# A change to a kernel

A Trainium2 kernel in Tile. Each change is traced through the code before it is run; then its result is given, and at the end why.

## The inputs

From the reference program:

~~~python
D_MODEL = 1024
BATCH = 1
SEQ = 256
DEPTH = 2
N_MEM = 256
HEAD_DIM = 64
ROT_DIM = HEAD_DIM // 4
ROPE_THETA = 500000.0
EPS = 1e-6
NEG_INF = -1e30
N_MIXERS = 3
A_HEADS = D_MODEL // HEAD_DIM
A_WIDTH = A_HEADS * HEAD_DIM
A_PATTERNS = ((128, 1), (512, 4), (2048, 16))
A_BLOCK = 64
B_HEADS = D_MODEL // (2 * HEAD_DIM)
B_WIDTH = B_HEADS * 2 * HEAD_DIM
B_QBLOCK = 128
C_HEADS = D_MODEL // HEAD_DIM
C_KV_HEADS = max(1, C_HEADS // 8)
C_GROUP = C_HEADS // C_KV_HEADS
C_Q_WIDTH = C_HEADS * HEAD_DIM
C_KV_WIDTH = C_KV_HEADS * HEAD_DIM
C_RADIUS = 128
C_BLOCK = 128
X_HEADS = 4
X_HEAD_DIM = D_MODEL // X_HEADS
_FF_RAW = -(-8 * D_MODEL // 3)
D_FF = -(-_FF_RAW // 256) * 256
N_A = len(range(0, DEPTH, N_MIXERS))
N_B = len(range(1, DEPTH, N_MIXERS))
N_C = len(range(2, DEPTH, N_MIXERS))
N_META = 16
DN_HEADS = 4
DN_DK = 128
DN_DV = 128
DN_KEY = DN_HEADS * DN_DK
DN_VAL = DN_HEADS * DN_DV
CONV_W = 4
CHUNK = 64
SA_HEADS = 8
SA_DH = 64
SA_W = SA_HEADS * SA_DH
def setup_inputs(seed=0):
    out = dict(first_inputs(seed))
    for name, value in second_inputs(seed + 1).items():
        if name != "x":
            out[name + "_2"] = value
    return out
def setup_inputs(seed=0):
    import zlib
    import numpy as np
    out = dict(_drawn_inputs(seed))
    spreads = {}
    factors = {'b_lam_q1': 5.668, 'dn_norm_g_2': 6.242, 'b_grp_2': 8.0, 'b_rtr_2': 4.083}
    for name, (base, spread) in spreads.items():
        noise = np.random.default_rng([zlib.crc32(name.encode()), seed]).standard_normal(out[name].shape)
        drawn = base * np.exp(spread * noise) if base else spread * noise
        out[name] = __import__('jax').numpy.asarray(drawn.astype(out[name].dtype))
    for name, factor in factors.items():
        out[name] = (out[name] * factor).astype(out[name].dtype)
    return out
~~~

## The kernel

This version passes the check below. Parts that the changes do not touch are left out, as marked.

~~~python
import contextlib
import itertools
import math
import numpy as np
import concourse.bass as bass
from concourse import mybir
F32 = mybir.dt.float32
F32R = mybir.dt.float32r
BF16 = mybir.dt.bfloat16
I32 = mybir.dt.int32
AF = mybir.ActivationFunctionType
ALU = mybir.AluOpType
AX = mybir.AxisListType
PSUM = bass.MemoryType.PSUM
D = 1024
S = 256
# ... lines 17 to 22 left out
def bcast_dram(ap, parts=128):
# ... lines 24 to 42 left out
        self.tc, self.nc, self.I = tc, nc, I
# ... lines 44 to 53 left out
    def turn(self, out, x, ident):
        self.nc.tensor.transpose(out, x, ident)
# ... lines 56 to 58 left out
    def copy(self, out, in_, scale=None):
# ... lines 60 to 74 left out
            x = self.act.tile([128, 2 * n, 512], F32R, name="hi" + tag, tag=tag)
            out += [x[:, 2 * i:2 * i + 2, :] for i in range(n)]
        return out
    def split(self, src, shape, g=None, hi=None):
# ... lines 79 to 81 left out
        lo = self.spl.tile(shape, F32R, name="wlo", tag="wlo")
# ... lines 83 to 96 left out
    def parts(self, w, c0, n, g=None, held=()):
        his = self.held(held if HELD else ())
        wv = w.rearrange("(k p) f -> p k f", p=128)
        got = {}
        def part(q):
            if q not in got:
                b = slice(2 * q, 2 * q + 2)
                raw = self.raw.tile([128, 2, n], F32, name="raw", tag="raw")
                self.nc.sync.dma_start(raw, wv[:, b, c0:c0 + n])
                got[q] = self.split(raw, [128, 2, n], None if g is None else g[:, b], his[q] if his else None)
            return got[q]
        return part
    def quarter(self, part, q, KB, ps, xh, xl):
        hi, lo = part(q)
# ... lines 111 to 115 left out
        part = self.parts(w, c0, n, g)
# ... lines 117 to 127 left out
        parts = [self.parts(w, c0, n, g, () if i else held) for i, c0 in enumerate(cs)]
# ... lines 129 to 150 left out
        nc.scalar.activation(junk, x, AF.Square, accum_out=ss)
# ... lines 152 to 154 left out
        hi = self.xp.tile([128, 8, 128], F32R, name="xTh", tag="xTh")
        lo = self.xp.tile([128, 8, 128], F32R, name="xTl", tag="xTl")
# ... lines 157 to 179 left out
        g = self.scr.tile([128, D], F32, name="gb", tag="gb", bufs=1)
# ... lines 181 to 188 left out
        nc.scalar.activation(junk, y, AF.Square, accum_out=st["ss"][:, half:half + 1])
# ... lines 190 to 200 left out
        st = [{}, {}]
# ... lines 202 to 223 left out
    nc, I = c.nc, c.I
    pos_i = c.cst.tile([128, 2], I32, name="pos_i")
    pos = c.cst.tile([128, 2], F32, name="pos")
# ... lines 227 to 260 left out
    tmp = c.cst.tile([128, 2, 8], F32, name="rtmp")
# ... lines 262 to 270 left out
    sh = [128, 8, 8]
# ... lines 272 to 306 left out
    st = {}
# ... lines 308 to 342 left out
    def turn(u, st):
        pt = c.pa.tile([128, 4, 128], F32, name="psP", tag="a")
        for i in range(2):
            for kt in range(2):
                c.turn(pt[:, 2 * i + kt, :], st["P"][:, i, kt * 128:(kt + 1) * 128], c.ident)
        st["PT"] = c.scr.tile([128, 4, 128], F32, name="PT", tag="PT", bufs=3)
        c.copy(st["PT"], pt)
# ... lines 350 to 373 left out
    nc, I = c.nc, c.I
    lam_init = 0.8 - 0.6 * math.exp(-0.3 * 1)
    lv = c.act.tile([128, 4, 64], F32, name="lv", tag="o0")
    for i, nm in enumerate(("b_lam_q1", "b_lam_k1", "b_lam_q2", "b_lam_k2")):
# ... lines 378 to 418 left out
    def turn(u, st):
        pt = c.pa.tile([128, 4, 128], F32, name="psP", tag="a")
        for i in range(2):
            for kt in range(2):
                c.turn(pt[:, 2 * i + kt, :], st["P"][:, i, kt * 128:(kt + 1) * 128], c.ident)
        st["PT"] = c.scr.tile([128, 4, 128], F32, name="PT", tag="PT", bufs=3)
        c.copy(st["PT"], pt)
# ... lines 426 to 450 left out
    nc, I = c.nc, c.I
# ... lines 452 to 476 left out
def cross(c, i, kv, gpost):
    nc, I = c.nc, c.I
# ... lines 479 to 482 left out
        tmp = c.scr.tile([128, 512], F32, name="qtmp", tag="qtmp", bufs=2)
        c.copy(tmp, ps, scale=r16[t])
# ... lines 485 to 488 left out
    def scores(u, st):
        t, hp = u
        P = st["P"] = c.scr.tile([128, 2, S], F32, name="P", tag="P", bufs=3)
# ... lines 492 to 499 left out
        nc.vector.tensor_reduce(m, ps, axis=AX.X, op=ALU.max, negate=True)
# ... lines 501 to 503 left out
    def turn(u, st):
        pt = c.pa.tile([128, 4, 128], F32, name="psP", tag="a")
        for j in range(2):
            for kt in range(2):
                c.turn(pt[:, 2 * j + kt, :], st["P"][:, j, kt * 128:(kt + 1) * 128], c.ident)
        st["PT"] = c.scr.tile([128, 4, 128], F32, name="PT", tag="PT", bufs=3)
        c.copy(st["PT"], pt)
# ... lines 511 to 525 left out
def ffn(c, i, gpost):
    nc, I = c.nc, c.I
# ... lines 528 to 532 left out
    NJ = DFF // 256
    post = [{}, {}]
    def down(js, hTs):
        ws = []
        for j in js:
            ws.append([])
            for half in range(2):
                raw = c.raw.tile([128, 2, 512], F32, name="raw", tag="raw")
                nc.sync.dma_start(raw, wd[:, 2 * j:2 * j + 2, half * 512:(half + 1) * 512])
                ws[-1].append(c.split(raw, [128, 2, 512]))
        last = js[-1] == NJ - 1
        order = [(half, t) for half in range(2) for t in range(2)]
        if last:
            order = [(half, t) for t in range(2) for half in range(2)]
        for half, t in order:
            for j, w, hT in zip(js, ws, hTs):
                for b in range(2):
                    c.mm3(ys[t][half], hT[0][:, b, t * 128:(t + 1) * 128], hT[1][:, b, t * 128:(t + 1) * 128],
                          w[half][0][:, b, :], w[half][1][:, b, :], j == 0 and b == 0, j == NJ - 1 and b == 1)
            if last:
                with c.tc.high_priority(PRIO):
                    c.post_half(ys[t][half], gpost, post[t], half)
                    if half:
                        c.post_end(t, post[t])
    def quarters(j, held=()):
        his = c.held(held if HELD else ())
        got = {}
        def part(q):
            if q not in got:
                b = slice(2 * q, 2 * q + 2)
                raw = c.raw.tile([128, 2, 512], F32, name="raw", tag="raw")
                nc.sync.dma_start(raw[:, :, 0:256], wgu[:, b, j * 256:(j + 1) * 256])
                nc.sync.dma_start(raw[:, :, 256:512], wgu[:, b, DFF + j * 256:DFF + (j + 1) * 256])
                got[q] = c.split(raw, [128, 2, 512], gin[:, b], his[q] if his else None)
            return got[q]
        return part
    def up(j, gu, part, q, t):
        c.quarter(part, q, 8, gu[t], *xT[t])
    def act(gu):
        hh = c.scr.tile([128, 2, 256], F32, name="hh", tag="P", bufs=3)
        for t in range(2):
            sg = c.scr.tile([128, 256], F32, name="sg", tag="sg", bufs=2)
            nc.scalar.activation(sg, gu[t][:, 0:256], AF.Silu, scale=rs[t])
            nc.vector.scalar_tensor_tensor(hh[:, t, :], gu[t][:, 256:512], rs[t], sg, op0=ALU.mult, op1=ALU.mult)
        pt = c.pa.tile([128, 2, S], F32, name="psh", tag="a")
        for t in range(2):
            for b in range(2):
                c.turn(pt[:, b, t * 128:(t + 1) * 128], hh[:, t, b * 128:(b + 1) * 128], c.ident)
        hTh = c.scr.tile([128, 2, S], F32R, name="hTh", tag="PT", bufs=3)
        hTl = c.scr.tile([128, 2, S], F32R, name="hTl", tag="hTl", bufs=2)
        nc.scalar.copy(hTh, pt)
        nc.vector.tensor_sub(hTl, pt, hTh.bitcast(F32))
        return hTh, hTl
    hTs = {}
    first = [[None, None] for _ in range(2)]
    parts = [quarters(0, ("qT", "kT")), quarters(1, ("mkT", "mv0", "mv1"))]
    for t, q in staggered(8):
        j, q = q // 4, q % 4
        if q == 0:
            first[j][t] = c.pa.tile([128, 512], F32, name="psgu", tag="a")
# ... lines 593 to 596 left out
    for j in range(2, NJ):
        gu = [c.pa.tile([128, 512], F32, name="psgu", tag="a") for _ in range(2)]
        part = quarters(j)
# ... lines 600 to 606 left out
def block1(c, dump=None):
    tc, nc, I = c.tc, c.nc, c.I
    with (
        tc.tile_pool(name="xp", bufs=4) as xp,
        tc.tile_pool(name="scr", bufs=2) as scr, tc.tile_pool(name="pa", bufs=4, space=PSUM) as pa,
        tc.tile_pool(name="py", bufs=4, space=PSUM) as py, tc.tile_pool(name="c1", bufs=1) as cst,
    ):
        c.xp, c.scr, c.pa, c.py, c.cst = xp, scr, pa, py, cst
# ... lines 615 to 620 left out
        for n, nm in enumerate(("mem_pre_g", "mem_kv_g", "ffn_pre_g")):
# ... lines 622 to 650 left out
def consts():
    i = np.arange(S)
    d = np.abs(i[:, None] - i[None, :])
    cnt = (d <= 64).astype(np.int32) + ((d % 4 == 0) & (d <= 256)) + ((d % 16 == 0) & (d <= 1024))
    lnc = np.where(cnt > 0, np.log(np.maximum(cnt, 1)), NEG).astype(np.float32)
    inv = (np.float32(500000.0) ** (-np.arange(0, 16, 2, dtype=np.float32) / 16)).astype(np.float32)
    return {"k_lnc": lnc, "k_invf": np.tile(inv, (128, 1)).astype(np.float32), "k_ident": np.eye(128, dtype=np.float32)}
NM = 16
W = S + NM
# ... lines 660 to 666 left out
def consts2(extra=None):
    p = np.arange(128)[:, None]
    j, i64 = p % 64, np.arange(64)[None, :]
    parts = {}
# ... lines 671 to 692 left out
class Area:
# ... lines 694 to 702 left out
    def at(self, o, shape):
        n = int(np.prod(shape[1:]))
        a, t = next((a, t) for a, b, t in self.t if a <= o < b)
        x = t[0:shape[0], o - a:o - a + n]
        return x if len(shape) == 2 else x.rearrange("p (a b) -> p a b", b=shape[2])
    def get(self, tag, shape):
        o, size, n = self.PLACES[tag]
        i = self.n.get(tag, 0)
# ... lines 711 to 717 stand in the diff
        self.G = 4 * len(tiles)
        self.parts = bases[-1] + n
        self.t0, self.t1 = tiles[0], tiles[-1] + 1
    def groups(self):
        for ti, t in enumerate(self.tiles):
# ... lines 723 to 728 left out
class Mixer2:
    def __init__(self, c, l, last):
        self.c, self.l, self.last = c, l, last
        self.k = c.k
        self.have = set()
        self.tiles = [0, 1] if last else [0, 1, 2]
# ... lines 735 to 738 left out
        while not all(n in self.have for n in names):
            yield WAIT
    def plan(self):
        out = [("small", 0, self.ev_small)]
        where = {"k": (512, self.ev_conv), "q": (0, self.ev_conv), "v": (1024, self.ev_conv),
                 "iq": (3592, self.ev_rope), "sq": (2056, self.ev_rope), "sk": (2568, self.ev_rope),
                 "sv": (3080, self.ev_copy), "z": (1536, self.ev_copy)}
        for nm in ORDER:
# ... lines 747 to 749 left out
    def wsplit(self, src):
        c, nc = self.c, self.c.nc
        hi = c.spl.tile([128, 8, 128], F32R, name="whi", tag="whi")
        lo = c.spl.tile([128, 8, 128], F32R, name="wlo", tag="wlo")
# ... lines 754 to 775 left out
    def projections(self):
# ... lines 777 to 783 left out
        for i, (nm, c0, ev) in enumerate(plan):
            split(i)
            hi, lo = splits.pop(i)
# ... lines 787 to 812 left out
        nc.scalar.activation(o, ps, AF.Copy, scale=cw[:, 36 + blk:37 + blk])
# ... lines 814 to 832 left out
        nc.scalar.activation(x, ps, AF.Copy, scale=1.0 if nm == "sk" else 0.125)
# ... lines 834 to 852 left out
        self.gates = c.gates[:, :, self.l, :]
# ... lines 854 to 884 left out
        for B in (BX, BM):
# ... lines 886 to 888 left out
                nc.tensor.matmul(pg[b:b + n, 0, B.t0:B.t1, :], k("U")[b:b + n, 0:n], g, start=True, stop=True)
# ... lines 890 to 893 left out
        for B in (BX, BM):
# ... lines 895 to 909 left out
        for B in (BX, BM):
# ... lines 911 to 932 left out
    def mat(self, B, tag="mat"):
        c, sh = self.c, [B.parts, B.G, B.n]
        if B is BX:
            return c.ar.get(tag + "64", sh)
        return c.mat.tile(sh, F32, name=tag + "16", tag=tag, bufs=8 if tag == "mat" else 1)
# ... lines 938 to 964 left out
        n, G, P = B.n, B.G, B.parts
        gv = lambda v: v[0:P, B.t0:B.t1, :].rearrange("p t h -> p (t h)")[:, :, None].to_broadcast([P, G, n])
        I64 = k("I64")[0:P, None, 0:n].to_broadcast([P, G, n])
# ... lines 968 to 980 left out
        n, G, P = B.n, B.G, B.parts
        FL = yield from self.factors(B, pool)
        bc = lambda m: m[0:P, None, 0:n].to_broadcast([P, G, n])
# ... lines 984 to 989 left out
        TT, T = self.mat(B), self.mat(B)
        nc.vector.tensor_mul(TT, LT, bc(k("L1")))
        nc.vector.tensor_sub(TT, bc(k("I64")), TT)
# ... lines 993 to 1000 left out
            nc.tensor.matmul(pt[b:b + n, g, :], TT[b:b + n, g, :], k("I64")[b:b + n, 0:n],
                             start=True, stop=True, skip_group_check=True)
# ... lines 1003 to 1034 left out
        n, G, P = B.n, B.G, B.parts
# ... lines 1036 to 1045 left out
        n, G = B.n, B.G
# ... lines 1047 to 1069 left out
        sc = c.sm.tile([128, 2, 3, 4], F32, name="ksc", tag="ksc")
# ... lines 1071 to 1184 left out
            on = c.tmp.tile([128, 4, 128], F32, name="on", tag="t2")
# ... lines 1186 to 1227 left out
    def index(self, t):
        c, nc, k = self.c, self.c.nc, self.k
        nk = NM + 128 * (t + 1)
        c0 = COL[t][0]
        acc = c.ar.get("acc", [128, W])
        for b in range(4):
            pss = [c.pB.tile([128, W], F32, name="psi", tag="a") for _ in range(2)]
            for j in range(2):
                nc.tensor.matmul(pss[j][:, 0:nk], self.iqT[64 * j:64 * j + 64, b, c0:c0 + 128],
                                 self.ikT[64 * j:64 * j + 64, 0:nk], start=True, stop=True)
            for j in range(2):
                h = 2 * b + j
                r = c.ar.get("rel", [128, W])
                nc.scalar.activation(r[:, 0:nk], pss[j][:, 0:nk], AF.Relu)
                if h == 0:
                    nc.vector.tensor_scalar(acc[:, 0:nk], r[:, 0:nk], self.iw[:, t, 0:1], None, op0=ALU.mult)
                else:
                    nc.vector.scalar_tensor_tensor(acc[:, 0:nk], r[:, 0:nk], self.iw[:, t, h:h + 1], acc[:, 0:nk],
                                                   op0=ALU.mult, op1=ALU.add)
            yield
        nc.vector.tensor_add(acc[:, nk - 128:nk], acc[:, nk - 128:nk], k("caus"))
        m8 = c.sm.tile([128, 8], F32, name="m8", tag="m8", bufs=2)
        for i in range(8):
            nc.vector.max(m8, acc[:, 0:nk])
            nc.vector.match_replace(out=acc[:, 0:nk], in_to_replace=m8, in_values=acc[:, 0:nk], imm_value=-3e38)
            if i % 2:
                yield
        nc.vector.tensor_scalar(acc[:, 0:nk], acc[:, 0:nk], -2e38, NEG, op0=ALU.is_gt, op1=ALU.mult)
        nc.vector.tensor_add(acc[:, nk - 128:nk], acc[:, nk - 128:nk], k("caus"))
        return acc
# ... lines 1258 to 1261 left out
        mx = c.sm.tile([128, 8], F32, name="dmx", tag="dmx", bufs=2)
# ... lines 1263 to 1322 left out
    def attend_meta(self):
        c, nc, k = self.c, self.c.nc, self.k
        sh = [NM, 4, NM]
        den = c.sm.tile([128, 8], F32, name="dden", tag="dden", bufs=2)
        mx = c.sm.tile([128, 8], F32, name="dmx", tag="dmx", bufs=2)
        Pm = c.tmp.tile([128, 8, NM], F32, name="Pm", tag="Pm", bufs=2)
        hv = lambda x, j: x[0:NM].rearrange("p (b j) -> p j b", j=2)[:, j, :]
        for j in range(2):
# ... lines 1331 to 1334 left out
            P = Pm[0:NM].rearrange("p (b j) k -> p j b k", j=2)[:, j]
# ... lines 1336 to 1345 left out
    def transposed(self):
# ... lines 1347 to 1350 left out
        for t in (0, 1, 2) if self.l else (0, 2, 1):
# ... lines 1352 to 1355 left out
            for k0 in ((0,) if t == 2 else (0, 4)):
# ... lines 1357 to 1361 left out
                hi, lo = (x[:, k0:k0 + kn, c0:c0 + n] for x in c.xT)
                nc.scalar.copy(hi, ps)
                nc.vector.tensor_sub(lo, ps, hi.bitcast(F32))
    def transposed_side(self):
# ... lines 1366 to 1374 left out
        hi, lo = (x[:, :, 0:NM] for x in c.xT)
# ... lines 1376 to 1422 left out
    def w_mms(self, ps, t, kb0, hi, lo):
        c0, n = COL[t]
        for j in range(2):
            kb = kb0 + j
            self.c.mm3(ps[0:n], self.mixT[0][:, kb, c0:c0 + n], self.mixT[1][:, kb, c0:c0 + n], hi[:, j, :], lo[:, j, :],
                       kb == 4, kb == 3)
    def w_first(self):
# ... lines 1430 to 1432 left out
        for half in range(2):
            yield from self.need("kv")
            parts = self.w_slab(half, 1)
# ... lines 1436 to 1443 left out
    def out(self):
# ... lines 1445 to 1447 left out
        hT = [c.big.tile([128, 4, W], F32, name="zT"), c.big.tile([128, 3, 512], F32, name="vb")]
        hT[1] = hT[1].rearrange("p t e -> p (t e)")[:, 0:4 * W].rearrange("p (k w) -> p k w", w=W)
        c.ahead(False)
        order, pl = [2, 0, 1] if 2 in self.tiles else [0, 1], {}
        for half in range(2):
            parts = slabs[half]
            ws = {}
# ... lines 1455 to 1476 left out
        self.c, self.st, self.small = c, {}, small
    def rows(self, which, l, g, b):
        nc, I = self.c.nc, self.c.I
# ... lines 1480 to 1498 left out
        self.c.nc.scalar.activation(h, h, AF.Identity, scale=r[0:n, 1:2], bias=r[0:n, 2:3])
# ... lines 1500 to 1513 left out
        st = self.st[2] = self.small.tile([128, 2, 6], F32, name="lst", tag="lst", bufs=3)
# ... lines 1515 to 1528 left out
def setup2(c, per):
# ... lines 1530 to 1534 left out
    c.ones = per.tile([128, 128], F32, name="ones")
    nc.vector.memset(c.ones, 1.0)
    c.ar = Area(per)
def setup2_rows(c, per):
# ... lines 1539 to 1541 left out
    c.gates = per.tile([128, 2, 2, 4], F32, name="gates")
    for l in range(2):
        nc.sync.dma_start(c.crow[49 * l:49 * l + 48, :], c.I["conv_w_2"][l].rearrange("w (b p) -> (w b) p", p=128))
        nc.sync.dma_start(c.crow[49 * l + 48:49 * l + 49, :], c.I["dn_norm_g_2"][l:l + 1, :])
# ... lines 1546 to 1581 stand in the diff
        m = c.ms.tile([128, N], F32, name=name + "m")
        nc.vector.tensor_reduce(m, x, axis=AX.X, op=ALU.max)
        t = c.ms.tile(sh, F32, name=name + "t")
        io = self.k("ior")[:, None, 0:n].to_broadcast(sh)
        nc.vector.tensor_tensor(t, x, m[:, :, None].to_broadcast(sh), op=ALU.is_equal)
        nc.vector.tensor_mul(t, t, io)
        i = c.ms.tile([128, N], F32, name=name + "i")
        nc.vector.tensor_reduce(i, t, axis=AX.X, op=ALU.min)
# ... lines 1590 to 1612 left out
    def logits(self, hT, t, half, ps, r=None):
# ... lines 1614 to 1616 left out
        for kb in range(4):
# ... lines 1618 to 1626 left out
    def route(self):
        c, nc, k, N, l, I = self.c, self.c.nc, self.k, self.N, self.l, self.c.I
        ms = c.ms
        self.hh = c.mx.tile([128, N, D], F32R, name="hhi", tag="hhi", bufs=1)
        self.hl = c.mx.tile([128, 2, D], F32R, name="hlo", tag="hlo", bufs=1)
        order = [2, 0, 1] if N == 3 else [0, 1]
# ... lines 1633 to 1658 left out
        gp = ms.tile([128, N], F32, name="gp")
        nc.vector.tensor_reduce(gp, t4, axis=AX.X, op=ALU.add)
        nc.vector.reciprocal(gp, gp)
        if N == 3:
            nc.vector.tensor_scalar(og[:, 2, :], og[:, 2, :], k("v16"), None, op0=ALU.mult)
# ... lines 1664 to 1684 left out
        pc = c.pY.tile([32, 1], F32, name="psn", tag="y")
        for t in range(N):
            nc.tensor.matmul(pc, Mf[:, t, :], c.ones16[:, 0:1], start=t == 0, stop=t == N - 1)
        key0 = ms.tile([128, N, 4], F32, name="key0")
# ... lines 1689 to 1692 left out
        self.key0 = key0
        self.ogb, self.pc, self.pp = ogb, pc, pp
# ... lines 1695 to 1697 left out
        g12 = self.g12 = ms.tile([128, 2, N], F32, name="g12")
        nc.vector.tensor_scalar(g12[:, 0], ex, 1.0, None, op0=ALU.add)
        nc.vector.reciprocal(g12[:, 0], g12[:, 0])
        nc.vector.tensor_mul(g12[:, 0], g12[:, 0], gp)
        nc.vector.tensor_mul(g12[:, 1], g12[:, 0], ex)
        if N == 3:
            nc.vector.tensor_scalar(g12[:, :, 2], g12[:, :, 2], k("v16"), None, op0=ALU.mult)
# ... lines 1705 to 1741 stand in the diff
        Gg = ms.tile([128, 1, N, 8], F32, name="Gg")
        nc.vector.tensor_reduce(Gg[:, 0], G.rearrange("p n g e -> p n e g"), axis=AX.X, op=ALU.add)
        v2 = ms.tile([128, 2, N, 8], F32, name="v2")
        nc.vector.tensor_mul(v2, self.o12, Gg.to_broadcast([128, 2, N, 8]))
        v = ms.tile([128, 2, N], F32, name="v")
        nc.vector.tensor_reduce(v, v2, axis=AX.X, op=ALU.add)
        if N == 3:
            nc.vector.tensor_scalar(v[:, :, 2], v[:, :, 2], k("out16"), None, op0=ALU.add)
            nc.vector.tensor_copy(v[64:64 + NM, :, 2], v[0:NM, :, 2])
        sh = [128, 2, N, NB]
        a = ms.tile(sh, F32, name="a")
        w = ms.tile(sh, F32, name="w")
        nc.vector.tensor_sub(a, v[:, :, :, None].to_broadcast(sh), k("io64b")[:, None, None, :].to_broadcast(sh))
        nc.vector.scalar_tensor_tensor(w, a, -OFF, a, op0=ALU.mult, op1=ALU.max)
        self.key = ms.tile([128, N, NB], F32, name="key")
        nc.vector.tensor_tensor(self.key, w[:, 0], w[:, 1], op=ALU.min)
        nc.vector.scalar_tensor_tensor(a, w, 63.5, self.g12[:, :, :, None].to_broadcast(sh), op0=ALU.is_lt, op1=ALU.mult)
        nc.vector.tensor_add(a[:, 0], a[:, 0], a[:, 1])
# ... lines 1760 to 1774 stand in the diff
            nc.sync.dma_start(r[:, :, 0:256], w("w1_2")[:, 4 * i:4 * i + 4, :])
# ... lines 1776 to 1801 stand in the diff
        terms = [(h, t) for t in range(2) for h in (self.hh, self.hl)] + ([(self.hh, 2)] if N == 3 else [])
        for u in us:
            ps = c.pX.tile([128, 2, n], F32, name="psxg", tag="x")
            for j in range(2):
                kb = 2 * u + j
                for i, (h, t) in enumerate(terms):
                    nc.tensor.matmul(ps[:, j, :], h[:, t, kb * 128:(kb + 1) * 128], Og[:, t, :],
# ... lines 1809 to 1811 left out
            nc.vector.tensor_scalar(xg[:, 2 * u + 1, :], ps[:, 1, :], g[:, 2 * u + 1:2 * u + 2], b[:, 2 * u + 1:2 * u + 2],
                                    op0=ALU.mult, op1=ALU.add)
    def back(self, Og, n, Os):
        c, nc, N = self.c, self.c.nc, self.N
        ps = c.pX.tile([128, self.no], F32, name="psO", tag="x")
        for t in range(N):
            m = 128 if t < 2 else 96
            c.turn(ps[0:n, 128 * t:128 * t + m], Og[0:m, t, :].bitcast(F32), c.ident[0:m, 0:m])
# ... lines 1820 to 1825 stand in the diff
        for u in us:
# ... lines 1827 to 1833 stand in the diff
        gu = st.pop("gu")
        gu = gu.rearrange("p (i a b) -> p i a b", i=2, b=128)
        sg = c.mx.tile([128, 2, 128], F32, name="sgm", tag="sgm")
        hm = st["hm"] = c.mx.tile([128, 2, 128], F32, name="hm", tag="hm") if hm is None else hm
        nc.scalar.activation(sg[0:n], gu[0:n, 0], AF.Silu)
        nc.vector.scalar_tensor_tensor(hm[0:n], gu[0:n, 1], gs[0:n], sg[0:n], op0=ALU.mult, op1=ALU.mult)
    def turn(self, st, n, hT=None):
        c, nc = self.c, self.c.nc
        pt = c.pX.tile([128, 2, 128], F32, name="psht", tag="x")
        hm = st.pop("hm")
        for b in range(2):
            c.turn(pt[:, b, 0:n], hm[0:n, b, :], c.ident[0:n, 0:n])
        st["hT"] = c.mx.tile([128, 2, 128], F32, name="hmT", tag="hmT") if hT is None else hT
# ... lines 1847 to 1858 stand in the diff
            yl = c.mx.tile([128, 512], F32R, name="yl", tag="yl")
# ... lines 1860 to 1866 stand in the diff
        for half, (yh, yl) in enumerate(ys):
            pool, tag = (c.pG, "g") if ln and half else (c.pS, "s")
            for t in range(2):
                ps = pool.tile([128, 512], F32, name="pssc", tag=tag)
                nc.tensor.matmul(ps, Os[0:n, 128 * t:128 * t + 128], yh[0:n], start=True, stop=False)
                nc.tensor.matmul(ps, Os[0:n, 128 * t:128 * t + 128], yl[0:n], start=False, stop=True)
                hs = c.hs[t][:, half * 512:half * 512 + 512]
                nc.vector.tensor_add(hs, hs, ps)
                if ln:
                    ln.stats(t, half)
        rs = [ln.factors(t) for t in range(2)] if ln else None
        if self.N == 3:
            ps = (c.pY if ln else c.pS).tile([64, 512], F32, name="pssm", tag="y" if ln else "s")
            for i in range(2):
                for half in range(2):
                    nc.tensor.matmul(ps, Os[0:n, 256 + 32 * half:320 + 32 * half], ys[half][i][0:n],
                                     start=(i, half) == (0, 0), stop=(i, half) == (1, 1))
            nc.vector.tensor_add(self.meta, self.meta, ps)
            if ln:
                ln.side(self.meta)
        if ln:
            for t in range(2):
                ln.finish(t, rs[t])
# ... lines 1890 to 1916 stand in the diff
        self.parts = self.parts + [c.mx.tile([128, 2048], F32, name="wx%d" % i, bufs=1) for i in range(self.n - 12)]
        many = lambda n, shape, dt, nm: [c.mx.tile(shape, dt, name=nm + str(i), tag=nm + str(i), bufs=1) for i in range(n)]
        self.xg = many(2, [128, 8, 256], F32, "xg")
        self.Og = many(2, [128, N, 256], F32R, "Og")
        self.no = 256 if N == 2 else 352
        self.Os = many(4, [128, self.no], F32R, "Os")
        if N == 3:
            self.meta = c.hs[2][0:64, 0:512]
# ... lines 1925 to 1971 stand in the diff
    c.router = []
# ... lines 1973 to 1982 left out
    with nc.allow_non_contiguous_dma(reason="gains as columns"):
        for l in range(2):
            for i, nm in enumerate(("ln1_g_2", "ln1_b_2")):
                nc.sync.dma_start(c.lncol[:, l, i, :], I[nm][l].rearrange("(k p) -> p k", p=128))
        c.ln2col = per.tile([128, 2, 8], F32, name="ln2col")
        for i, nm in enumerate(("ln2_g_2", "ln2_b_2")):
            nc.sync.dma_start(c.ln2col[:, i, :], I[nm][0].rearrange("(k p) -> p k", p=128))
# ... lines 1990 to 1996 stand in the diff
    pool = lambda nm, bufs, **k: c.tc.tile_pool(name=nm, bufs=bufs, reuse_waits="tile", **k)
    with (
        pool("mx", 2) as c.mx, pool("ms", 1) as c.ms,
        pool("pX", 2, space=PSUM) as c.pX, pool("pG", 2, space=PSUM) as c.pG,
        pool("pY", 2, space=PSUM) as c.pY, pool("pS", 2, space=PSUM) as c.pS,
    ):
        with c.tc.manual_schedule(engines={mybir.EngineType.SP}) if SPM else contextlib.nullcontext():
# ... lines 2004 to 2010 left out
def body(tc, I, out):
    nc = tc.nc
    c = Ctx(tc, nc, I)
    with tc.tile_pool(name="per", bufs=1) as per:
# ... lines 2015 to 2019 left out
        with (
            tc.tile_pool(name="act", bufs=1) as c.act, tc.tile_pool(name="raw", bufs=RAWS) as raw,
            tc.tile_pool(name="spl", bufs=HIS) as spl, tc.tile_pool(name="small", bufs=3) as small,
# ... lines 2023 to 2025 left out
        with tc.tile_pool(name="per2", bufs=1, reuse_waits="tile") as per2:
# ... lines 2027 to 2051 left out
    arrays, I = {}, {}
    for name, a in given.items():
        arrays[f"in_{name}_dram"] = a
        I[name] = nc.dram_tensor(f"in_{name}_dram", a.shape, mybir.dt.from_np(a.dtype), kind="ExternalInput").ap()
# ... lines 2056 to 2060 left out
~~~

## The check

Each version is built for the chip and then run in the instruction-level simulator with its race detector on. The run must end, and the outputs must be finite and agree with the reference within bounds. A version can fail by a data race, a semaphore race, a deadlock, NaN or inf, wrong values, a read of memory that it has not written, or a refusal by the build. The simulator fills memory that was never written with NaN and refuses most reads of bytes that still belong to an earlier tile. Tile gives a tile its slot at its first write; tiles of one tag take their slots in the order in which the code first writes them, while other ready work may be reordered; a deadlock over slots is found when the kernel is built.

## Change 1, to the kernel above

~~~diff
--- before.py
+++ after.py
@@ -711,7 +711,7 @@
         self.n[tag] = i + 1
         return self.at(o + size * (i % n), shape)
     def parts(self):
-        return [self.at(2048 * i, [128, 2048]) for i in range(12)]
+        return [self.at(2048 * i, [128, 2048]) for i in (6, 7, 8, 0, 1, 2, 3, 4, 5, 9, 10, 11)]
 class Blk:
     def __init__(self, bases, n, tiles, levels):
         self.bases, self.n, self.tiles, self.levels = bases, n, tiles, levels
@@ -1546,36 +1546,47 @@
     nc.sync.dma_start(c.gates[:, 0], bcast_dram(c.I["a_log_2"]))
     nc.sync.dma_start(c.gates[:, 1], bcast_dram(c.I["dt_bias_2"]))
 NE, DE = 32, 256
-NP = NE // 2
-NB = NE + 8
-FIRST = (0, 8, 16, 24, 4, 12, 20, 28)
+FIRST = (0, 8, 16, 24, 12)
 NF = len(FIRST)
-OFF = 1000.0
+BIG = 3
+SMALL = 24
+FREE = BIG + SMALL
+GROUPS = [2] * ((NF + BIG) // 2) + [4] * (SMALL // 4)
+START = [sum(GROUPS[:g]) for g in range(len(GROUPS) + 1)]
+NG = len(GROUPS)
+MAIN = START[NG]
+OVER = 20
+NB = MAIN + OVER
+OFF = 100000.0
 SPM = 1
 def consts3():
     p = np.arange(128)[:, None]
     q = np.arange(128)[None, :]
     row = lambda x: np.tile(np.asarray(x), (128, 1))
     first = np.isin(np.arange(NE), FIRST)
-    return {"Us128": p < q, "io64": row(np.arange(64)), "ior": row(np.arange(8) - 100), "v16": p < NM,
-            "out16": 1e5 * (p >= NM), "io64b": row(64 * np.arange(NB)), "iob": row(np.arange(NB)),
-            "st0": row(64 * (NF - first)), "g64": row(64 * np.argsort(FIRST)),
-            "few": np.where(p < NE, np.where(first[p % NE], 1e9, 0.5), 0), "own": q[:, 0:4] // 2 == p // 64}
-def part_places(n):
-    of = lambda p, i: [(p, i, b) for b in range(2)] if 0 <= p < NP else []
-    freed = [x for p in range(NP + 1) for x in of(p, 0) + of(p, 1) + of(p - 1, 2)]
-    out = {}
-    for k, x in enumerate(x for p in range(NP) for i in range(3) for x in of(p, i)):
-        out[x] = k if k < n else out[freed[k - n]]
-    rest = [k for k in range(n) if k not in (out[NP - 1, 2, 0], out[NP - 1, 2, 1])]
-    out.update({(NP, i, b): rest[2 * i + b] for i in range(3) for b in range(2)})
-    return out
+    num = np.array([FIRST.index(e) if e in FIRST else 0 for e in range(NE)])
+    b = np.arange(NB)
+    big = np.where((b >= NF) & (b < NF + BIG), b - NF, np.where(b >= MAIN, b - MAIN + BIG, -1000))
+    return {"io64": row(np.arange(64)), "ior": row(np.arange(8) - 100), "v16": p < NM,
+            "out16": 1e5 * (p >= NM), "io64b": row(64 * b), "iob1": row(b + 1), "big": row(big), "iop": p,
+            "st64": np.where(p < NE, 64 * first[p % NE], 0), "r64": row(64 * first), "rnum": row(64 * num),
+            "rfree": row(64 * NF - 64 * first), "own2": q[:, 0:4] // 2 == p // 64, "own4": q[:, 0:8] // 2 == p // 32}
+def parts(g):
+    return [(g, i, b) for i in range(3) for b in range(GROUPS[g])]
+USED = [x for g in range(NG) for x in parts(g)]
+LOADED = [x for g in range(NG) for x in sorted(parts(g), key=lambda x: START[g] < NF <= START[g] + x[2])]
+AHEAD = 12
+LATE = 2
 class Moe:
     def __init__(self, c, l, tiles):
         self.c, self.l, self.tiles, self.N = c, l, tiles, len(tiles)
         self.k = c.k
         self.n = 14 if l == 0 else 15
-        self.order = part_places(self.n)
+        self.at = {}
+        for k, x in enumerate(LOADED):
+            self.at[x] = k if k < self.n else self.at[USED[k - self.n]]
+        last = [self.at[x] for x in parts(NG - 1)]
+        self.spare = [k for k in range(self.n) if k not in last]
     def onehot(self, x, n, name, oh=None):
         c, nc, N = self.c, self.c.nc, self.N
         sh = [128, N, n]
@@ -1705,37 +1716,69 @@
     def blocks(self):
         c, nc, k, N = self.c, self.c.nc, self.k, self.N
         ms = c.ms
+        col = lambda nm: ms.tile([32, 1], F32, name=nm)
+        row = lambda nm: ms.tile([128, 32], F32, name=nm)
         pos = ms.tile([128, N, 32], F32, name="pos")
         nc.vector.tensor_copy(pos, self.pp)
-        first = lambda x: x.rearrange("p n (g e) -> p n g e", e=4)[:, :, :, 0]
-        cnt = ms.tile([32, 1], F32, name="cnt")
-        nx = ms.tile([32, 1], F32, name="nx")
-        nc.vector.tensor_copy(cnt, self.pc)
-        nc.vector.tensor_scalar(nx, cnt, k("few")[0:32], None, op0=ALU.is_gt)
-        for j in (1, 2, 3, 4):
-            nc.vector.scalar_tensor_tensor(nx, cnt, 64.0 * j + 0.5, nx, op0=ALU.is_gt, op1=ALU.add)
-        px = c.pX.tile([128, 33], F32, name="psx", tag="x")
-        nc.tensor.matmul(px[:, 0:32], nx.to_broadcast([32, 128]), k("Us")[0:32, 0:32], start=True, stop=True)
-        nc.tensor.matmul(px[0:32, 32:33], k("U")[0:32, 0:32], nx, start=True, stop=True)
-        S = ms.tile([128, 32], F32, name="S")
-        nc.vector.scalar_tensor_tensor(S, px[:, 0:32], 64.0, k("st0"), op0=ALU.mult, op1=ALU.add)
-        inc = ms.tile([32, 1], F32, name="inc")
-        nc.vector.tensor_scalar(inc, px[0:32, 32:33], float(NF), None, op0=ALU.add)
+        r, t = col("r"), col("t")
+        bs = ms.tile([32, 2], F32, name="bs")
+        nc.vector.tensor_scalar(r, self.pc, k("st64")[0:32], 0.0, op0=ALU.subtract, op1=ALU.max)
+        nc.vector.tensor_scalar(bs[:, 0:1], r, 32.5, None, op0=ALU.is_gt)
+        for j in (2, 3, 4):
+            nc.vector.scalar_tensor_tensor(bs[:, 0:1], r, 64.0 * j - 31.5, bs[:, 0:1], op0=ALU.is_gt, op1=ALU.add)
+        nc.vector.scalar_tensor_tensor(t, bs[:, 0:1], -64.0, r, op0=ALU.mult, op1=ALU.add)
+        nc.vector.tensor_scalar(bs[:, 1:2], t, 0.5, None, op0=ALU.is_gt)
+        px = c.pX.tile([128, 97], F32, name="psx", tag="x")
+        for i, (j, m) in enumerate(((0, k("Us")[0:32, 0:32]), (0, k("I64")[0:32, 0:32]), (1, k("Us")[0:32, 0:32]),
+                                    (0, c.ones[0:32, 0:1]))):
+            n = m.shape[1]
+            nc.tensor.matmul(px[:, 32 * i:32 * i + n], bs[:, j:j + 1].to_broadcast([32, 128]), m, start=True, stop=True)
+        nb = ms.tile([128, 2], F32, name="nb")
+        nc.vector.tensor_scalar(nb[:, 0:1], px[:, 96:97], float(BIG), None, op0=ALU.min)
+        nc.vector.tensor_scalar(nb[:, 1:2], px[:, 96:97], -float(BIG), 0.0, op0=ALU.add, op1=ALU.max)
+        LB, L, o, sB = row("LB"), row("L"), row("o"), row("sB")
+        nc.vector.tensor_copy(LB, px[:, 0:32])
+        nc.vector.tensor_copy(L, px[:, 32:64])
+        nc.vector.tensor_scalar(sB, px[:, 64:96], nb[:, 0:1], None, op0=ALU.add)
+        nc.vector.tensor_scalar(o, sB, FREE - 0.5, nb[:, 1:2], op0=ALU.is_ge, op1=ALU.mult)
+        nc.vector.tensor_add(sB, sB, o)
+        lo, hi, sc = col("lo"), col("hi"), col("sc")
+        j32 = ms.tile([32, 32], F32, name="j32")
+        for src, dst in ((LB, lo), (sB, sc)):
+            nc.vector.tensor_tensor_reduce(out=j32, in0=src[0:32], in1=k("I64")[0:32, 0:32], scale=1.0, scalar=0.0,
+                                           op0=ALU.mult, op1=ALU.add, accum_out=dst)
+        nc.vector.tensor_add(hi, lo, bs[:, 0:1])
+        nc.vector.scalar_tensor_tensor(sc, sc, NF + 1.0, bs[:, 1:2], op0=ALU.add, op1=ALU.mult)
         le = ms.tile([32, NB + 1], F32, name="le")
-        nc.vector.tensor_scalar(le[:, 0:NB], k("iob")[0:32], inc, None, op0=ALU.is_ge)
-        nc.vector.tensor_copy(le[:, NB:NB + 1], nx)
-        G = ms.tile([128, N, 32], F32, name="G")
-        nc.vector.tensor_add(G, pos, S[:, None, :].to_broadcast([128, N, 32]))
-        d = ms.tile([128, 1, NF], F32, name="d8")
-        nc.vector.tensor_sub(d, k("g64")[:, None, :], first(S[:, None, :]))
-        m = ms.tile([128, N, NF], F32, name="m8")
-        nc.vector.scalar_tensor_tensor(m, first(pos), 63.5, d.to_broadcast([128, N, NF]), op0=ALU.is_lt, op1=ALU.mult)
-        nc.vector.tensor_add(first(G), first(G), m)
+        e = le[:, 0:NB]
+        nc.vector.tensor_scalar(e, k("big")[0:32], lo, None, op0=ALU.is_ge)
+        nc.vector.scalar_tensor_tensor(e, k("big")[0:32], hi, e, op0=ALU.is_lt, op1=ALU.mult)
+        nc.vector.scalar_tensor_tensor(e, k("iob1")[0:32], sc, e, op0=ALU.is_equal, op1=ALU.add)
+        nc.vector.tensor_reduce(le[:, NB:NB + 1], le[:, MAIN:NB], axis=AX.X, op=ALU.add)
         pe = c.pX.tile([1, NB + 1], F32, name="pse", tag="x")
-        nc.tensor.matmul(pe, c.ones[0:32, 0:1], le, start=True, stop=True)
+        nc.tensor.matmul(pe[:, 0:NB], k("iop")[0:32], le[:, 0:NB], start=True, stop=True)
+        nc.tensor.matmul(pe[:, NB:NB + 1], c.ones[0:32, 0:1], le[:, NB:NB + 1], start=True, stop=True)
         self.ii = ms.tile([1, NB + 1], I32, name="ii")
-        nc.vector.tensor_scalar(self.ii[:, 0:NB], pe[:, 0:NB], NE - 1.0, None, op0=ALU.min)
-        nc.vector.tensor_scalar(self.ii[:, NB:NB + 1], pe[:, NB:NB + 1], float(NF), None, op0=ALU.add)
+        nc.vector.tensor_copy(self.ii, pe)
+        T = row("T")
+        nc.vector.scalar_tensor_tensor(T, L, 64.0, k("r64"), op0=ALU.mult, op1=ALU.add)
+        nc.vector.tensor_sub(sB, sB, L)
+        nc.vector.scalar_tensor_tensor(sB, sB, 64.0, k("rfree"), op0=ALU.mult, op1=ALU.add)
+        nc.vector.scalar_tensor_tensor(LB, LB, 64.0, k("rfree"), op0=ALU.mult, op1=ALU.add)
+        bc = lambda x: x[:, None, :].to_broadcast([128, N, 32])
+        G, m = (ms.tile([128, N, 32], F32, name=nm) for nm in "Gm")
+        nc.vector.tensor_add(G, pos, bc(LB))
+        nc.vector.tensor_scalar(G, G, 64.0 * (NF + BIG) - 0.5, 64.0 * (MAIN - NF - BIG), op0=ALU.is_ge, op1=ALU.mult)
+        nc.vector.tensor_sub(LB, LB, sB)
+        nc.vector.tensor_add(G, G, bc(LB))
+        nc.vector.tensor_tensor(m, pos, bc(T), op=ALU.is_lt)
+        nc.vector.tensor_mul(G, G, m)
+        nc.vector.tensor_add(G, G, bc(sB))
+        nc.vector.tensor_tensor(m, pos, bc(k("r64")), op=ALU.is_lt)
+        nc.vector.tensor_add(pos, pos, G)
+        nc.vector.tensor_sub(G, bc(k("rnum")), G)
+        nc.vector.tensor_mul(G, G, m)
+        nc.vector.tensor_add(G, G, pos)
         s4 = [128, N, 4, 8]
         G = G.rearrange("p n (g e) -> p n g e", e=8)
         nc.vector.tensor_mul(G, G, self.ogb)
@@ -1760,15 +1803,15 @@
         self.C = ms.tile([128, N, NB, 2], F32R, name="C")
         nc.scalar.copy(self.C[:, :, :, 0], a[:, 0])
         nc.vector.tensor_sub(self.C[:, :, :, 1], a[:, 0], self.C[:, :, :, 0].bitcast(F32))
-    def places(self, p):
-        return [[self.parts[self.order[p, i, b]].rearrange("p (k f) -> p k f", f=D if i == 2 else 512) for i in range(3)]
-                for b in range(2)]
-    def load(self, p, b, i, e):
+    def place(self, k, i):
+        return self.parts[k].rearrange("p (k f) -> p k f", f=D if i == 2 else 512)
+    def places(self, g):
+        return [[self.place(self.at[g, i, b], i) for i in range(3)] for b in range(GROUPS[g])]
+    def load(self, r, i, e):
         c, nc, I, l = self.c, self.c.nc, self.c.I, self.l
         def w(nm):
             a = I[nm][l, e] if isinstance(e, int) else I[nm][l][bass.ds(e, 1)].rearrange("a k f -> (a k) f")
             return a.rearrange("(k p) f -> p k f", p=128)
-        r = self.places(p)[b][i]
         if i == 2:
             nc.sync.dma_start(r, w("w2_2"))
         else:
@@ -1776,26 +1819,25 @@
             nc.sync.dma_start(r[:, :, 256:512], w("w3_2")[:, 4 * i:4 * i + 4, :])
     def ahead(self, rest):
         self.parts = self.c.ar.parts()
-        for p in range(2):
-            for i in range(3):
-                for b in range(2):
-                    if rest == ((p, i, b) == (1, 1, 0)):
-                        self.load(p, b, i, FIRST[2 * p + b])
+        for k, (g, i, b) in enumerate(LOADED[0:AHEAD]):
+            if rest == (k == LATE):
+                self.load(self.place(k, i), i, FIRST[START[g] + b])
     def slots(self, b, n, Og, key=None):
         nc, k = self.c.nc, self.k
         key = self.key if key is None else key
-        sh = [128, n, 64]
+        sh = [128, n, Og.shape[2] // n]
         for t in range(self.N):
-            nc.vector.tensor_tensor(Og[:, t, :].rearrange("p (e s) -> p e s", e=n), k("io64")[:, None, :].to_broadcast(sh),
+            nc.vector.tensor_tensor(Og[:, t, :].rearrange("p (e s) -> p e s", e=n),
+                                    k("io64")[:, None, 0:sh[2]].to_broadcast(sh),
                                     key[:, t, b:b + n, None].to_broadcast(sh), op=ALU.is_equal)
-    def gates(self, p, Og, gs):
-        c, nc = self.c, self.c.nc
-        gp = c.pX.tile([128, 4], F32, name="psgt", tag="x")
+    def gates(self, b, n, Og, gs):
+        c, nc = self.c, self.c.nc
+        gp = c.pX.tile([128, 2 * n], F32, name="psgt", tag="x")
         for t in range(self.N):
-            nc.tensor.matmul(gp, Og[:, t, :], self.C[:, t, 2 * p:2 * p + 2, :], start=t == 0, stop=t == self.N - 1)
-        j = c.ms.tile([128, 4], F32, name="jg", tag="jg", bufs=2)
-        nc.vector.tensor_tensor_reduce(out=j, in0=gp, in1=self.k("own"), scale=1.0, scalar=0.0, op0=ALU.mult, op1=ALU.add,
-                                       accum_out=gs)
+            nc.tensor.matmul(gp, Og[:, t, :], self.C[:, t, b:b + n, :], start=t == 0, stop=t == self.N - 1)
+        j = c.ms.tile([128, 8], F32, name="jg", tag="jg", bufs=2)
+        nc.vector.tensor_tensor_reduce(out=j[:, 0:2 * n], in0=gp, in1=self.k("own%d" % n), scale=1.0, scalar=0.0,
+                                       op0=ALU.mult, op1=ALU.add, accum_out=gs)
     def gather(self, Og, xg, n, us):
         c, nc, N = self.c, self.c.nc, self.N
         g, b = (c.lncol[:, self.l, i, :] for i in range(2))
@@ -1820,6 +1862,7 @@
         nc.scalar.copy(Os[0:n], ps[0:n])
     def up(self, st, xg, ws, us):
         c, nc = self.c, self.c.nc
+        n = 128 // len(ws)
         if "gu" not in st:
             st["gu"] = c.pG.tile([128, 512], F32, name="psgu", tag="g")
         gu = st["gu"]
@@ -1827,7 +1870,7 @@
             for j in range(4):
                 kb = 4 * u + j
                 for b, w in enumerate(ws):
-                    nc.tensor.matmul(gu[64 * b:64 * b + 64], xg[:, kb, 64 * b:64 * b + 64], w[u][:, j, :],
+                    nc.tensor.matmul(gu[n * b:n * b + n], xg[:, kb, n * b:n * b + n], w[u][:, j, :],
                                      start=kb == 0, stop=kb == 7, skip_group_check=True)
     def act(self, st, gs, n, hm=None):
         c, nc = self.c, self.c.nc
@@ -1847,12 +1890,12 @@
         nc.scalar.copy(st["hT"][:, :, 0:n], pt[:, :, 0:n])
     def down(self, st, ws, n):
         c, nc = self.c, self.c.nc
-        hT, st["y"] = st.pop("hT"), []
+        hT, st["y"], s = st.pop("hT"), [], n // len(ws)
         for half in range(2):
             py = c.pY.tile([128, 512], F32, name="psy", tag="y")
             for fb in range(2):
                 for b, w in enumerate(ws):
-                    end = nc.tensor.matmul(py[64 * b:64 * b + 64], hT[:, fb, 64 * b:64 * b + 64],
+                    nc.tensor.matmul(py[s * b:s * b + s], hT[:, fb, s * b:s * b + s],
                                      w[2][:, fb, half * 512:half * 512 + 512], start=fb == 0, stop=fb == 1,
                                      skip_group_check=True)
             yh = c.mx.tile([128, 512], F32R, name="yh", tag="yh")
@@ -1860,7 +1903,6 @@
             nc.scalar.copy(yh[0:n], py[0:n])
             nc.vector.tensor_sub(yl[0:n], py[0:n], yh[0:n].bitcast(F32))
             st["y"].append((yh, yl))
-        return end
     def scatter(self, st, Os, n, ln=None):
         c, nc = self.c, self.c.nc
         ys = st.pop("y")
@@ -1890,27 +1932,36 @@
     def number(self, i, top, **k):
         return self.c.nc.values_load(self.ii[0:1, i:i + 1], min_val=0, max_val=top,
                                      skip_runtime_bounds_check_because="from whole numbers in that range", **k)
-    def load_pair(self, p, at=None):
-        es = [FIRST[2 * p + b] if p < NF // 2 else self.number(2 * p + b, NE - 1, engines=[mybir.EngineType.SP]) for b in range(2)]
-        for i in range(3):
-            for b in range(2):
-                self.load(p if at is None else at, b, i, es[b])
+    def refill(self, used):
+        while self.loaded < min(self.n + used, len(LOADED)):
+            g, i, b = x = LOADED[self.loaded]
+            B = START[g] + b
+            if B not in self.es:
+                self.es[B] = FIRST[B] if B < NF else self.number(B, NE - 1, engines=[mybir.EngineType.SP])
+            self.load(self.place(self.at[x], i), i, self.es[B])
+            self.loaded += 1
     def further(self, nb, p):
         c = self.c
         with c.tc.If(nb > 2 * p):
-            self.load_pair(p, NP)
-            Og, xg, Os, st = self.Og[1][:, :, 0:128], self.xg[1][:, :, 0:128], self.Os[1], {}
-            self.slots(2 * p, 2, Og)
-            self.gates(p, Og, self.gs[1])
+            es = [self.number(MAIN + 2 * p + b, NE - 1, engines=[mybir.EngineType.SP]) for b in range(2)]
+            def part(i):
+                r = [self.place(self.spare[b], i) for b in range(2)]
+                for b in range(2):
+                    self.load(r[b], i, es[b])
+                return r
+            Og, xg, Os, gs, st = self.Og[1][:, :, 0:128], self.xg[1][:, :, 0:128], self.Os[2], self.gs[2], {}
+            self.slots(MAIN + 2 * p, 2, Og)
+            self.gates(MAIN + 2 * p, 2, Og, gs)
             self.gather(Og, xg, 128, range(4))
             self.back(Og, 128, Os)
-            self.up(st, xg, self.places(NP), range(2))
+            for u in range(2):
+                self.up(st, xg, [{u: r} for r in part(u)], (u,))
             tmp = self.xg[1][:, :, 128:256]
-            self.act(st, self.gs[1], 128, tmp[:, 0:2])
+            self.act(st, gs, 128, tmp[:, 0:2])
             self.turn(st, 128, tmp[:, 2:4])
-            self.down(st, self.places(NP), 128)
+            self.down(st, [{2: r} for r in part(2)], 128)
             self.scatter(st, Os, 128)
-            if p + 1 < NB // 2:
+            if p + 1 < OVER // 2:
                 self.further(nb, p + 1)
     def run(self, nxt):
         c, nc, l, N = self.c, self.c.nc, self.l, self.N
@@ -1925,47 +1976,48 @@
         self.gs = many(4, [128, 1], F32, "gs")
         self.route()
         st = {}
-        def quad(q, part):
+        def two(q, part):
             Og, xg = self.Og[q % 2], self.xg[q % 2]
+            b, n = START[2 * q], GROUPS[2 * q]
             ogs = [Og[:, :, 128 * i:128 * i + 128] for i in range(2)]
             if part == 0:
-                self.slots(4 * q, 4, Og, None if q else self.key0)
+                self.slots(b, 2 * n, Og, None if q else self.key0)
             self.gather(Og, xg, 256, (2 * part, 2 * part + 1))
             if q == 0 and part:
                 self.blocks()
             if part == (q == 0):
                 for i in range(2):
-                    self.gates(2 * q + i, ogs[i], self.gs[(2 * q + i) % 4])
+                    self.gates(b + n * i, n, ogs[i], self.gs[(2 * q + i) % 4])
             self.back(ogs[part], 128, self.Os[(2 * q + part) % 4])
-        quad(0, 0)
-        tokens = lambda p: self.xg[p // 2 % 2][:, :, 128 * (p % 2):128 * (p % 2) + 128]
-        for p in range(NP):
-            if p > 1:
-                self.load_pair(p)
-            w, st[p] = self.places(p), {}
-            self.up(st[p], tokens(p), w, (0,))
-            if p:
-                self.turn(st[p - 1], 128)
-            else:
-                quad(0, 1)
-            self.up(st[p], tokens(p), w, (1,))
-            self.act(st[p], self.gs[p % 4], 128)
-            if p:
-                self.down(st[p - 1], self.places(p - 1), 128)
-            if p < NP - 2:
-                quad(p // 2 + 1, p % 2)
-            if p == NP - 2:
-                gb = self.xg[0].rearrange("p k s -> p (k s)")
+        self.es, self.loaded, used = {}, AHEAD, 0
+        self.refill(0)
+        two(0, 0)
+        last = NG - 1
+        for g in range(NG):
+            if g == last:
+                self.further(self.number(NB, OVER), 0)
+                gb = self.xg[1].rearrange("p k s -> p (k s)")
                 ln = LayerNorm(c, c.ms)
                 ln.rows(2, l, gb[:, 0:D], gb[:, D:2 * D])
-            if p:
-                self.scatter(st.pop(p - 1), self.Os[(p - 1) % 4], 128)
-        last = NP - 1
-        self.further(self.number(NB, NB), NP)
+            w, st[g] = self.places(g), {}
+            xg = self.xg[g // 2 % 2][:, :, 128 * (g % 2):128 * (g % 2) + 128]
+            for u in range(2):
+                self.up(st[g], xg, w, (u,))
+                if g == u == 0:
+                    two(0, 1)
+                used += len(w)
+                self.refill(used)
+            self.act(st[g], self.gs[g % 4], 128)
+            if g:
+                self.scatter(st.pop(g - 1), self.Os[(g - 1) % 4], 128)
+            if g < NG - 2:
+                two(g // 2 + 1, g % 2)
+            self.turn(st[g], 128)
+            self.down(st[g], w, 128)
+            used += len(w)
+            self.refill(used)
         if nxt:
             nxt.ahead()
-        self.turn(st[last], 128)
-        self.down(st[last], self.places(last), 128)
         self.scatter(st.pop(last), self.Os[last % 4], 128, ln)
 def setup3(c, per):
     nc, I = c.nc, c.I
@@ -1990,7 +2042,10 @@
     c.ones16 = per.tile([128, 128], BF16, name="ones16")
     nc.vector.memset(c.ones16, 1.0)
     c.Us16 = per.tile([128, 128], BF16, name="Us16")
-    nc.vector.tensor_copy(c.Us16, c.k("Us128"))
+    nc.vector.memset(c.Us16, 0.0)
+    nc.vector.memset(c.Us16[0:64, 64:128], 1.0)
+    for i in (0, 64):
+        nc.vector.tensor_copy(c.Us16[i:i + 64, i:i + 64], c.k("Us")[i:i + 64])
     c.rt = per.tile([128, 2, 36], F32, name="rt")
     c.lg = per.tile([128, 3, 36], F32, name="lg")
 def block2_moe(c, m, nxt):
~~~

### Trace

**Step 1. The diff, hunk by hunk.**
- `Area.parts`: same twelve 2048-wide areas, permuted so that 6, 7, 8 come first.
- Constants: five preloaded experts, groups of two 64-slot or four 32-slot blocks, new table entries; `Us128`, `few`, `st0`, `g64`, `iob` go.
- `Moe.__init__`: slot map `at`, list `spare`.
- `blocks`: new prefix sums; `ms` tiles, PSUM tag "x" (`px` 97 columns, `pe` NB + 1).
- `place`/`places`/`load`/`ahead`: loads addressed by slot.
- `slots`, `gates`: block width and count vary; `jg` is 8 wide.
- `up`, `down`: output slices of 32 or 64 partitions.
- `refill`, `further`: loads follow use; overflow uses `Og[1]`, `xg[1]`, `Os[2]`, `gs[2]`.
- `run`: new order of act, scatter, turn, down and `further`.
- `setup3`: `Us16` built from `Us`.

**Step 2. Constants.** NF = 5, `GROUPS` = four 2s and six 4s, NG = 10, `START` = 0, 2, 4, 6, 8, 12, 16, 20, 24, 28, 32. MAIN = 32, NB = 52, FREE = 27, and MAIN = NF + FREE. `own4` has 8 columns, `own2` 4, which matches `2 * n`. Table columns go from about 327 to 340, a small growth; the pool total cannot be formed from the printed lines.

**Step 3. Weight slots.** Does permuting the areas break the early loads? The old late one was (1,1,0), the ninth part, area 8. The new one is k = 2, and list entry 2 is area 8. The other eleven cover the same areas, so the timing of `ahead` still fits.

With n = 14, `refill(0)` loads k = 12 and 13. Group 2 has blocks 4 and 5, and the sort puts b = 0 first, so these are block 4, `FIRST[4]`. With n = 15, k = 14 is (2,2,0), again block 4. The first `number` call, for block 5, comes after `two(0, 1)`, which has run `blocks` and so written `ii`. The last group holds 12 consecutive recycled slots, leaving 2 or 3 in `spare`; `part` needs two.

**Step 4. Block arithmetic.** Non-first expert with 70 tokens: r = 70 > 32.5 gives one big block; 70 > 96.5 fails; t = 6 > 0.5 gives a small one. With 272: four big ones, t = 16. A small block never exceeds 32.

Big index 0 to 2 lands at blocks 5 to 7 and higher at 32 on, and `big` agrees. A small index of 27 or more gains `nb[:, 1:2]`, and NF + 27 = 32. For a first expert with pos < 64, `G` ends as `pos + rnum`. For pos below `T` it is `pos + LB` plus the jump; otherwise `pos + sB`. All agree with `e`.

Can overflow exceed 20? At most 544 assignments exist; sixteen experts of 33 give 16 big blocks, 13 past the first three, so 20 holds for that worst pattern.

**Step 5. Operands in `blocks`.** `px` takes four matmuls into disjoint columns of one bank, each with `start=True`. The Trainium skill's PSUM page says that `first_mm` clears bits and not data; none of these accumulates later, so the values stand. `tensor_tensor_reduce` reads SBUF only, from partition 0. `bs` has both columns written before the matmuls. `le[:, NB:NB + 1]` is written by the reduce before `pe`. Values to 31 convert exactly into I32.

**Step 6. 32-wide outputs.** `gu[n * b:n * b + n]` with n = 32 starts at 0, 32, 64, 96. The Trainium skill's TensorE page allows those column positions, and has_written is kept per quadrant and column, so the four groups do not clear each other. `slots` for q = 2: 256 // 8 = 32, legal against `io64[:, None, 0:32]`.

`Us16`: diagonal blocks from `Us`, the upper right one, the rest zero. That equals p < q if `Us` is the strict triangle, as the old exclusive prefix required.

**Step 7. Rotation of `Og`, `xg`, `Os`, `gs`.** At g = 0, `two(1, 0)` fills `xg[1]`; at g = 2, `two(2, 0)` rewrites `xg[0]` after the ups of groups 0 and 1. At g = 7, `two(4, 1)` finishes `xg[0]` for groups 8 and 9. `two` at g writes `Os[(g+2)%4]`, whose earlier group g − 2 was scattered at g − 1. `further` takes `Os[2]`, `gs[2]`, last used by group 6, and groups 8 and 9 use 0 and 1. No stale operand here.

**Step 8. Slots of `yh` and `yl` in the new order.** `yl = c.mx.tile([128, 512], F32R, name="yl", tag="yl")` gives no `bufs`, `yh` likewise, and the pool is `pool("mx", 2)`. Each `down` writes two of each, one per half, so one group's `y` fills both slots of both tags.

First trips: g = 0 runs `down(0)`, both slots taken. At g = 1, `self.scatter(st.pop(g - 1), ...)` reads them, and `down(1)` comes afterwards. A middle trip, g = 5: scatter(4), then down(5). These are fine.

Last trips: g = 8 ends in `down(8)`, so `yh` and `yl` are full. At g = 9, `if g == last:` opens the body, and `self.further(self.number(NB, OVER), 0)` stands before that trip's `scatter(8)`. Inside the If is `self.down(st, [{2: r} for r in part(2)], 128)`, which needs a `yh` slot. Both are held by group 8 until `scatter(8)` has read them, and `scatter(8)` is written after the If.

**Step 9. Can `scatter(8)` be moved ahead of the If?** Its matmuls write `ps = pool.tile([128, 512], F32, name="pssc", tag=tag)`, tag "s". `further`'s own scatter writes tiles of the same tag, earlier in the code. First writes of one tag keep code order, so `scatter(8)`'s `pssc` must follow those of `further`. Those need `further`'s `y`, which needs the slots of group 8's `y`. The cycle closes: `further` down → release by `scatter(8)` → tag "s" order → `further` scatter → `further` down. An If is also scheduled as one unit, so nothing outside can slip into its middle.

The old order called `self.scatter(st.pop(p - 1), ...)` for the last but one pair before `self.further(...)`, and ran the last `down` after it, so no `y` was alive across the If. The token counts do not matter, because the body is built in any case.

**Step 10. Remaining places.** `hmT`, `hm`, `sgm` of group 8 are consumed by its `down` and `act`; `further` passes its own `tmp`. `gb` on `xg[1]` follows `further`. None of these adds a fault.

**Step 11. Forecast.** The arithmetic and addressing hold where they are printed. The fault is the `further` call between `down(8)` and `scatter(8)` with two-slot `yh`/`yl`. It is independent of data and schedule, and it should be met while the kernel is built, as a deadlock over slots.

Verdict before the run: it deadlocks (chance of passing: 5 in 100).

### Result

The version deadlocked.

~~~text
DeadlockException: Deadlock detected!
Tile yh_12184 (needed by I-12072, BassTileConditionalBlock from kernel.py::1945) is waiting for a slot of tag 'yh' (without tag= or offset=, a tile's tag is its name) of pool 'mx' (bufs=2); all of that tag's slots are held by yh_12046, yh_12059.
If the tiles on a line above must be live at the same time, raise bufs= for their tag or give some of them another tag.
  line 2112, in kernel: with _tile.TileContext(nc, schedule_with_timeline_sim=True) as tc:
~~~

## Trying a fix

Steps 8 and 9 found this: I-12072, the conditional block at line 1945, is the If of `further`; yh_12184 is its `yh`, and yh_12046 and yh_12059 are group 8's two halves. `scatter(8)` must be written before the `further` call.

~~~diff
--- before.py
+++ after.py
@@ -1996,4 +1996,5 @@
         for g in range(NG):
             if g == last:
+                self.scatter(st.pop(g - 1), self.Os[(g - 1) % 4], 128)
                 self.further(self.number(NB, OVER), 0)
                 gb = self.xg[1].rearrange("p k s -> p (k s)")
@@ -2009,5 +2010,5 @@
                 self.refill(used)
             self.act(st[g], self.gs[g % 4], 128)
-            if g:
+            if 0 < g < last:
                 self.scatter(st.pop(g - 1), self.Os[(g - 1) % 4], 128)
             if g < NG - 2:
~~~

Group 8's two `yh` and two `yl` tiles are read before the If, so its first `down` finds free slots, and each nested level scatters before the next. Tag "s" order now agrees. Groups 0 to 7 keep their place, and no tile is added. The remaining risk is a fault that the build's early stop hid, such as the ten nested levels, the loads into `spare` or the new block arithmetic; it weighs moderately. Chance of passing: 77 in 100.

The patched version passed the check.

The run confirms that the build now gets past the `If` and that the outputs meet the bounds; the patched version was not run on a chip. The patch cures the order. It is not the only possible repair, as the word "must" above suggests. Calling `further` after the scatter's old place was not tried either. The lines that fill `gb` would then have to follow it, since `gb` lies in `xg[1]`, into which `further` gathers. That the two holders are group 8's halves is inferred from the code.

## Why change 1 failed

A tile waits while all slots of its tag are held, as the message shows. The reader that would free the slots, `scatter(8)`, was written after the block and writes tiles of tag "s", as the block's own scatter does. Because first writes of one tag keep code order and an `If` is scheduled as one unit, that reader could not run before the block or inside it. Before the change, the preceding pair's scatter stood before `further` and the last `down` after it, so no `y` was live across the block.

On a chip. The build stops while the instructions are being ordered, so no program exists and nothing reaches a chip.

The trace in hindsight. The trace's forecast was right, and by the cause that the message reports. Steps 8 and 9 decided it: the first counted the slots at the `further` call, the second supplied why the later scatter could not move forward. The message shows the held slots, not that chain, and the patched version's pass agrees with both.

Step 10 has one slip against the printed code: group 8's `hm` is read by `turn`, not by `down` or `act`. Since `turn(8)` also precedes `further`, its conclusion stands.

Step 4's 20-block overflow bound was argued from one pattern, and Step 6 rested on a left-out line for `Us` being a strict triangle. The patched version keeps that arithmetic and those tables, so its pass supports them for the inputs tested and no further.

To carry over. When a call that takes tiles from a shared tag is moved between a producer and its later consumer, count the live tiles of that tag at the call, especially if the call sits inside a conditional block that is scheduled as one unit.
